# HGRN2 mixer: sigmoid denominators moved from the pool engine to the scalar engine, and the q path rescheduled on the vector and pool engines

A Trainium2 kernel in raw Bass, reviewed for correctness before it was run.

## The reference

~~~python
import jax, jax.numpy as jnp
from jax import lax
import numpy as np
D_MODEL = 1024
BATCH = 1
SEQ = 512
DEPTH = 2
N_MIXERS = 2
MEM_LEN = 256
EPS = 1e-6
HG_HEADS = 8
HG_DIM = D_MODEL // HG_HEADS
HG_WIDTH = HG_HEADS * HG_DIM
HG_CHUNK = 64
GM_CHUNK = 128
GM_GROUPS = 8
GM_WIDTH = 2 * D_MODEL
GM_GROUP_DIM = GM_WIDTH // GM_GROUPS
XA_HEADS = 4
XA_DIM = D_MODEL // XA_HEADS
XA_WIDTH = XA_HEADS * XA_DIM
D_FF = 2816
N_HGRN = (DEPTH + 1) // 2
N_GMLP = DEPTH // 2
HG_IN = 4 * HG_WIDTH + XA_WIDTH
GM_IN = 2 * GM_WIDTH + XA_WIDTH
kernel_name = "hybrid_hgrn2_gmlp_memory_macaron"
def rmsnorm(x, g):
    xf = x.astype(jnp.float32)
    y = xf * lax.rsqrt(jnp.mean(xf * xf, axis=-1, keepdims=True) + EPS)
    return (y * g.astype(jnp.float32)).astype(x.dtype)
def layernorm(x, g, b):
    xf = x.astype(jnp.float32)
    mu = jnp.mean(xf, axis=-1, keepdims=True)
    xc = xf - mu
    y = xc * lax.rsqrt(jnp.mean(xc * xc, axis=-1, keepdims=True) + EPS)
    return (y * g.astype(jnp.float32) + b.astype(jnp.float32)).astype(x.dtype)
def swiglu_ffn(h, w_in, w_out):
    gate, up = jnp.split(h @ w_in, 2, axis=-1)
    return (jax.nn.silu(gate) * up) @ w_out
def memory_attention(zq, mem_k, mem_v):
    B, T, _ = zq.shape
    q = zq.reshape(B, T, XA_HEADS, XA_DIM)
    s = jnp.einsum('bthd,bmhd->bhtm', q, mem_k).astype(jnp.float32) * (XA_DIM ** -0.5)
    p = jax.nn.softmax(s, axis=-1).astype(mem_v.dtype)
    o = jnp.einsum('bhtm,bmhd->bthd', p, mem_v)
    return o.reshape(B, T, XA_WIDTH)
def hgrn2_recurrence(q, k, v, log_f):
    B, T, H, Dk = q.shape
    Dv = v.shape[-1]
    n = T // HG_CHUNK
    def to_chunks(a):
        return a.reshape(B, n, HG_CHUNK, H, a.shape[-1]).transpose(1, 0, 3, 2, 4)
    qc, kc, vc, lc = to_chunks(q), to_chunks(k), to_chunks(v), to_chunks(log_f)
    causal = jnp.tril(jnp.ones((HG_CHUNK, HG_CHUNK), dtype=bool))
    def step(S, inp):
        qn, kn, vn, ln = inp
        b = jnp.cumsum(ln, axis=2)
        b_last = b[:, :, -1:, :]
        q_dec = qn * jnp.exp(b)
        k_inv = kn * jnp.exp(-b)
        a = jnp.einsum('bhtk,bhsk->bhts', q_dec, k_inv)
        a = jnp.where(causal, a, 0.0)
        o = jnp.einsum('bhts,bhsv->bhtv', a, vn) + jnp.einsum('bhtk,bhkv->bhtv', q_dec, S)
        S_new = jnp.exp(b_last[:, :, 0, :])[..., None] * S + jnp.einsum(
            'bhsk,bhsv->bhkv', kn * jnp.exp(b_last - b), vn)
        return S_new, o
    S0 = jnp.zeros((B, H, Dk, Dv), jnp.float32)
    _, o = lax.scan(step, S0, (qc, kc, vc, lc))
    return o.transpose(1, 0, 3, 2, 4).reshape(B, T, H, Dv)
def hgrn2_mixer(zq, zf, zi, zg, lb, gnorm_g):
    B, T, _ = zq.shape
    shp = (B, T, HG_HEADS, HG_DIM)
    q = jax.nn.silu(zq.astype(jnp.float32)).reshape(shp)
    lbh = lb.astype(jnp.float32).reshape(HG_HEADS, HG_DIM)
    f = lbh + (1.0 - lbh) * jax.nn.sigmoid(zf.astype(jnp.float32).reshape(shp))
    k = 1.0 - f
    v = zi.astype(jnp.float32).reshape(shp)
    o = hgrn2_recurrence(q, k, v, jnp.log(f))
    o = rmsnorm(o, gnorm_g) * jax.nn.silu(zg.astype(jnp.float32).reshape(shp))
    return o.reshape(B, T, HG_WIDTH).astype(zq.dtype)
def chunked_spatial_gating(zu, zv, ln_g, ln_b, w_s, b_s):
    B, T, _ = zu.shape
    n = T // GM_CHUNK
    u = jax.nn.gelu(zu, approximate=False)
    v = layernorm(jax.nn.gelu(zv, approximate=False), ln_g, ln_b)
    vc = v.reshape(B, n, GM_CHUNK, GM_GROUPS, GM_GROUP_DIM)
    causal = jnp.tril(jnp.ones((GM_CHUNK, GM_CHUNK), dtype=bool))
    w = jnp.where(causal[None], w_s, 0.0).astype(v.dtype)
    mixed = jnp.einsum('gts,bnsgc->bntgc', w, vc) + b_s.T.astype(v.dtype)[None, None, :, :, None]
    return u * mixed.reshape(B, T, GM_WIDTH)
def setup_inputs(seed: int = 0) -> dict:
    key = jax.random.key(seed)
    ks = iter(jax.random.split(key, 32))
    def nrm(shape, scale):
        return jax.random.normal(next(ks), shape, jnp.float32) * scale
    def gain(shape):
        return 1.0 + nrm(shape, 0.05)
    return {
        "x": nrm((BATCH, SEQ, D_MODEL), 1.0),
        "mem": nrm((BATCH, MEM_LEN, D_MODEL), 1.0),
        "mem_norm": gain((D_MODEL,)),
        "lb_logits": nrm((DEPTH + 1, HG_WIDTH), 0.1),
        "ffn1_norm": gain((DEPTH, D_MODEL)),
        "ffn1_w_in": nrm((DEPTH, D_MODEL, 2 * D_FF), D_MODEL ** -0.5),
        "ffn1_w_out": nrm((DEPTH, D_FF, D_MODEL), D_FF ** -0.5),
        "mix_norm": gain((DEPTH, D_MODEL)),
        "mem_w_kv": nrm((DEPTH, D_MODEL, 2 * XA_WIDTH), D_MODEL ** -0.5),
        "hgrn_w_in": nrm((N_HGRN, D_MODEL, HG_IN), D_MODEL ** -0.5),
        "hgrn_gnorm": gain((N_HGRN, HG_DIM)),
        "hgrn_w_out": nrm((N_HGRN, HG_WIDTH + XA_WIDTH, D_MODEL), (HG_WIDTH + XA_WIDTH) ** -0.5),
        "gmlp_w_in": nrm((N_GMLP, D_MODEL, GM_IN), D_MODEL ** -0.5),
        "gmlp_ln_g": gain((N_GMLP, GM_WIDTH)),
        "gmlp_ln_b": nrm((N_GMLP, GM_WIDTH), 0.02),
        "gmlp_w_s": nrm((N_GMLP, GM_GROUPS, GM_CHUNK, GM_CHUNK), GM_CHUNK ** -0.5),
        "gmlp_b_s": 1.0 + nrm((N_GMLP, GM_GROUPS, GM_CHUNK), 0.1),
        "gmlp_w_out": nrm((N_GMLP, GM_WIDTH + XA_WIDTH, D_MODEL), (GM_WIDTH + XA_WIDTH) ** -0.5),
        "ffn2_norm": gain((DEPTH, D_MODEL)),
        "ffn2_w_in": nrm((DEPTH, D_MODEL, 2 * D_FF), D_MODEL ** -0.5),
        "ffn2_w_out": nrm((DEPTH, D_FF, D_MODEL), D_FF ** -0.5),
        "final_norm": gain((D_MODEL,)),
    }
def reference(x, mem, mem_norm, lb_logits, ffn1_norm, ffn1_w_in, ffn1_w_out, mix_norm, mem_w_kv,
              hgrn_w_in, hgrn_gnorm, hgrn_w_out, gmlp_w_in, gmlp_ln_g, gmlp_ln_b, gmlp_w_s, gmlp_b_s,
              gmlp_w_out, ffn2_norm, ffn2_w_in, ffn2_w_out, final_norm):
    B, T, _ = x.shape
    M = mem.shape[1]
    mem_n = rmsnorm(mem, mem_norm)
    lower_bounds = jnp.cumsum(jax.nn.softmax(lb_logits.astype(jnp.float32), axis=0), axis=0)
    for i in range(DEPTH):
        x = x + 0.5 * swiglu_ffn(rmsnorm(x, ffn1_norm[i]), ffn1_w_in[i], ffn1_w_out[i])
        h = rmsnorm(x, mix_norm[i])
        mk, mv = jnp.split(mem_n @ mem_w_kv[i], 2, axis=-1)
        mk = mk.reshape(B, M, XA_HEADS, XA_DIM)
        mv = mv.reshape(B, M, XA_HEADS, XA_DIM)
        j = i // N_MIXERS
        if i % N_MIXERS == 0:
            z = h @ hgrn_w_in[j]
            zq, zf, zi, zg, zx = jnp.split(z, [HG_WIDTH, 2 * HG_WIDTH, 3 * HG_WIDTH, 4 * HG_WIDTH], axis=-1)
            o_mix = hgrn2_mixer(zq, zf, zi, zg, lower_bounds[i], hgrn_gnorm[j])
            w_out = hgrn_w_out[j]
        else:
            z = h @ gmlp_w_in[j]
            zu, zv, zx = jnp.split(z, [GM_WIDTH, 2 * GM_WIDTH], axis=-1)
            o_mix = chunked_spatial_gating(zu, zv, gmlp_ln_g[j], gmlp_ln_b[j], gmlp_w_s[j], gmlp_b_s[j])
            w_out = gmlp_w_out[j]
        o_mem = memory_attention(zx, mk, mv)
        x = x + jnp.concatenate([o_mix, o_mem], axis=-1) @ w_out
        x = x + 0.5 * swiglu_ffn(rmsnorm(x, ffn2_norm[i]), ffn2_w_in[i], ffn2_w_out[i])
    return rmsnorm(x, final_norm)
_drawn_inputs = setup_inputs
def setup_inputs(seed=0):
    import zlib
    import numpy as np
    out = dict(_drawn_inputs(seed))
    spreads = {}
    factors = {'mem_norm': 8.0,
     'lb_logits': 49.357,
     'gmlp_ln_g': 18.53,
     'gmlp_ln_b': 46.871,
     'hgrn_gnorm': 5.54,
     'gmlp_b_s': 6.622,
     'ffn2_norm': 6.035}
    for name, (base, spread) in spreads.items():
        noise = np.random.default_rng([zlib.crc32(name.encode()), seed]).standard_normal(out[name].shape)
        drawn = base * np.exp(spread * noise) if base else spread * noise
        out[name] = __import__('jax').numpy.asarray(drawn.astype(out[name].dtype))
    for name, factor in factors.items():
        out[name] = (out[name] * factor).astype(out[name].dtype)
    return out
~~~

## The kernel before

This version passed the check below.

Parts that the change does not touch are left out, as marked.

~~~python
from contextlib import ExitStack
import numpy as np
import concourse.bass as bass
from concourse import mybir
from concourse.alu_op_type import AluOpType as ALU
F32 = mybir.dt.float32
F32R = mybir.dt.float32r
I32 = mybir.dt.int32
ACT = mybir.ActivationFunctionType
AX_X = mybir.AxisListType.X
P = 128
EPS = 1e-6
D = 1024
DB = D // P
T = 512
MEM = 256
MB = MEM // P
FF = 2816
FB = FF // P
HEADS = 8
CHUNK = 64
NCH = T // CHUNK
TB = T // P
GW = 2048
GB = GW // P
GROUPS = 8
XH = 4
XSCALE = 256 ** -0.5
KU = 8
LANES = 4
VECTORS = (("mem_norm", DB), ("ffn1_norm", 2 * DB), ("mix_norm", 2 * DB), ("ffn2_norm", 2 * DB),
           ("final_norm", DB), ("lb_logits", 3 * DB), ("hgrn_gnorm", 1), ("gmlp_ln_g", GB), ("gmlp_ln_b", GB))
ROWS = {}
# ... lines 34 to 37 left out
NROWS = _at
# ... lines 39 to 50 left out
def hybrid_trunk(nc, a, out):
# ... lines 52 to 58 left out
    LAST_QUAD = Phase.quad
# ... lines 60 to 66 left out
    OUT_ROWS = {"ffn_out": [(0, 0, 8), (8, 8, 8), (16, 16, FB - 16)],
                "hgrn_out": [(8, 16, 8), (0, 0, 8)],
                "gmlp_out": [(16, 16, 8), (0, 0, 8), (8, 8, 8)]}
    GAINS = [ROWS["ffn1_norm"], ROWS["mix_norm"], ROWS["ffn2_norm"],
             ROWS["ffn1_norm"] + DB, ROWS["mix_norm"] + DB, ROWS["ffn2_norm"] + DB, ROWS["final_norm"]]
    k_scratch = nc.dram_tensor("k_scratch", (32, P, MEM), F32).ap()
    v_scratch = nc.dram_tensor("v_scratch", (32, P, MEM), F32).ap()
    with ExitStack() as ctx:
        def sb(name, shape, dt=F32):
            return ctx.enter_context(nc.sbuf_tensor(name, shape, dt))
        sems = {}
        def sem(name):
            if name not in sems:
                sems[name] = ctx.enter_context(nc.semaphore(name))
            return sems[name]
        x = sb("x", [P, DB, T])
        with nc.sbuf_tensor("raw", [P, LANES, KU, P], F32) as raw:
# ... lines 84 to 86 left out
        ident = sb("ident", [P, P])
        ones = sb("ones", [P, P])
        vecs = sb("vecs", [P, NROWS])
        rstd = sb("rstd", [P, T])
# ... lines 91 to 96 left out
        with nc.sbuf_tensor("h_hi", [P, DB, T], F32R) as h_hi, nc.sbuf_tensor("h_lo", [P, DB, T], F32R) as h_lo:
# ... lines 98 to 100 left out
        with nc.sbuf_tensor("act_hi", [P, 24, T], F32R) as act_hi, nc.sbuf_tensor("act_lo", [P, 24, T], F32R) as act_lo:
            pass
        work = sb("work", [P, 48, T])
        acc = [ctx.enter_context(nc.psum_tensor(f"acc{i}", [P, T], F32)) for i in range(LANES)]
        mix = [ctx.enter_context(nc.psum_tensor(f"mix{i}", [P, T], F32)) for i in range(4)]
# ... lines 106 to 115 left out
        def loop(eng, lo, hi, body):
            if hi - lo == 1:
                body(lo)
            else:
                with eng.Fori(lo, hi) as it:
                    body(it)
        def stand_alone(eng):
            eng.sem_inc(sem("wait_passed"), 1)
        def ahead(q, j):
# ... lines 125 to 138 left out
        class Attention:
# ... lines 140 to 190 left out
            def vector(self, dve, s):
# ... lines 192 to 197 left out
                if s % 2 == 1 and s >= 3 and (s - 3) // 2 < XH:
# ... lines 199 to 204 left out
                    dve.wait_ge(sem("max_done"), 2 * (n + 1))
                    dve.tensor_scalar(neg, mx, -XSCALE, None, ALU.mult).then_inc(sem("neg_max_ready"), 1)
                if s % 2 == 1 and s >= 5 and (s - 5) // 2 < XH:
                    h = (s - 5) // 2
# ... lines 209 to 214 left out
                if s % 2 == 1 and s >= 3 and (s - 3) // 2 < XH:
                    n = XH * self.layer + (s - 3) // 2
                    dve.wait_ge(sem("exp_done"), TB * (n + 1))
                    dve.reciprocal(inv, tot).then_inc(sem("inv_ready"), 1)
                    dve.wait_ge(sem("inv_ready"), n + 1)
                    for tb in range(TB):
                        dve.tensor_scalar(self.p[:, tb, :], self.p[:, tb, :], inv[:, tb:tb + 1], None,
                                          ALU.mult).then_inc(sem("p_ready"), 1)
            def scalar(self, act, s):
# ... lines 224 to 230 left out
                if s % 2 == 1 and s >= 3 and (s - 3) // 2 < XH:
# ... lines 232 to 236 left out
                    for tb in range(TB):
                        act.activation(self.p[:, tb, :], mix[tb // 2][:, (tb % 2) * MEM:(tb % 2 + 1) * MEM], ACT.Exp,
                                       bias=small[:, 4 + tb:5 + tb], scale=XSCALE,
                                       accum_out=small[:, 8 + tb:9 + tb]).then_inc(sem("exp_done"), 1)
                if s % 2 == 0 and s >= 4 and (s - 4) // 2 < XH:
# ... lines 242 to 248 left out
        class Hgrn:
            def __init__(self, phase):
                self.ph = phase
                (self.q, self.k, self.b, self.eb, self.enb, self.qdec, self.kinv,
                 self.khat) = (work[:, 8 + i, :] for i in range(8))
                self.vT, self.sg, self.khat_t, self.v_t, self.a_m = (work[:, 32 + i, :] for i in range(5))
# ... lines 255 to 260 left out
            def tensor(self, pe, h, j, finish):
                n = h - 1
                pairs = [slice(P * i, P * (i + 1)) for i in range(TB)]
                if j == 0:
                    if finish:
                        pe.wait_ge(sem("state_done"), (NCH - 1) * n)
                    else:
                        pe.wait_ge(sem("o_mem_lo"), 2 * XH)
                    pe.wait_ge(acc_read, self.ph.g0 + 2 * XH + LANES * h - 1)
                    for c in pairs:
                        m = pe.transpose(mix[3][:, c], self.vT[:, c], ident[:])
                    m.then_inc(sem("v_turned"), 1)
                    pe.wait_ge(sem("qdec_ready"), 2 * (n + 1))
                    if finish:
                        pe.wait_ge(sem("o_log"), n)
                    for i, c in enumerate(pairs):
                        m = pe.matmul(mix[2][:, c], self.kinv[:, c], self.qdec[:, c], start=True, stop=True)
                    m.then_inc(sem("a_done"), 1)
                    pe.wait_ge(sem("khat_ready"), n + 1)
                    for c in pairs:
                        m = pe.transpose(mix[0][:, c], self.khat[:, c], ident[:])
                    m.then_inc(sem("khat_turned"), 1)
                if j == 1:
                    pe.wait_ge(sem("khat_t_ready"), n + 1)
                    pe.wait_ge(sem("v_t_ready"), n + 1)
                    for c in range(NCH - 1):
                        half, cols = slice(CHUNK * (c % 2), CHUNK * (c % 2 + 1)), pairs[c // 2]
                        bank = mix[3 * (c % 2)]
                        m = pe.matmul(bank[:, P * (c // 2):P * (c // 2 + 1)], self.khat_t[half, cols],
                                      self.v_t[half, cols], start=True, stop=True)
                    m.then_inc(sem("kv_done"), 1)
                    pe.wait_ge(sem("a_masked"), n + 1)
                    if finish:
                        pe.wait_ge(sem("o_scaled"), n)
                    for i, c in enumerate(pairs):
                        pe.matmul(mix[1][:, c], self.v_t[:, c], self.a_m[:, c], start=(i == 0), stop=False,
                                  skip_group_check=True)
                if j == 2:
                    pe.wait_ge(sem("state_done"), (NCH - 1) * (n + 1))
                    for c in range(1, NCH):
                        cols = slice(CHUNK * c, CHUNK * (c + 1))
                        m = pe.matmul(mix[1][:, cols], self.state[:, P * (c - 1):P * c], self.qdec[:, cols],
                                      start=False, stop=(c == NCH - 1), skip_group_check=True)
                    m.then_inc(sem("o_done"), 1)
                if j == 3:
                    pe.wait_ge(sem("o_squared"), n + 1)
                    pe.matmul(mix[2][:], ones[:], tmp[:, 4, :], start=True, stop=True).then_inc(sem("oss_done"), 1)
            def unit_of(self, h, j):
                return LANES * (self.ph.q0 + 2 + h) + j
            def vector(self, dve, h, j, own, mixer, finish):
                n = h - 1
                if j == 0:
                    if mixer:
                        dve.wait_ge(sem("khat_ready"), n + 1)
                        dve.wait_ge(unit_done, self.unit_of(h, 0))
                        dve.tensor_tensor(tmp[:, 2, :], acc[3][:], rstd[:], ALU.mult).then_inc(acc_read, 1)
                    if finish:
                        dve.wait_ge(sem("o_rstd"), n)
                        dve.scalar_tensor_tensor(tmp[:, 5, :], mix[1][:], vecs[:, ROWS["hgrn_gnorm"]:ROWS["hgrn_gnorm"] + 1],
                                                 tmp[:, 5, :], ALU.mult, ALU.mult).then_inc(sem("o_scaled"), 1)
                    if own:
                        dve.wait_ge(unit_done, self.unit_of(h, 1))
                        dve.tensor_tensor(tmp[:, 0, :], acc[0][:], rstd[:], ALU.mult).then_inc(acc_read, 1)
                    if mixer:
                        dve.wait_ge(sem("a_done"), n + 1)
                        stand_alone(dve)
                        dve.copy_predicated(self.a_m, self.mask, mix[2][:]).then_inc(sem("a_masked"), 1)
                        dve.wait_ge(sem("g_den"), n + 1)
                        dve.reciprocal(tmp[:, 3, :], tmp[:, 3, :]).then_inc(sem("g_sig"), 1)
                    if finish:
                        dve.wait_ge(sem("o_hi"), n)
                        dve.tensor_tensor(act_lo[:, h - 2, :], tmp[:, 4, :], f32(act_hi[:, h - 2, :]),
                                          ALU.subtract).then_inc(sem("o_lo"), 1)
                if j == 1 and own:
                    dve.wait_ge(sem("q_den"), h + 1)
                    dve.reciprocal(tmp[:, 1, :], tmp[:, 1, :]).then_inc(sem("q_sig"), 1)
                if j == 2:
                    if own:
                        dve.wait_ge(unit_done, self.unit_of(h, 2))
                        if mixer:
                            dve.wait_ge(sem("g_ready"), n + 1)
                        dve.tensor_tensor(tmp[:, 2, :], acc[1][:], rstd[:], ALU.mult).then_inc(acc_read, 1)
                    if mixer:
                        dve.wait_ge(sem("kv_done"), n + 1)
                        for c in range(NCH - 1):
                            dst = self.state[:, P * c:P * (c + 1)]
                            kv_c = mix[3 * (c % 2)][:, P * (c // 2):P * (c // 2 + 1)]
                            if c == 0:
                                dve.tensor_copy(dst, kv_c).then_inc(sem("state_done"), 1)
                            else:
                                dve.wait_ge(sem("state_done"), (NCH - 1) * n + c)
                                dve.scalar_tensor_tensor(dst, self.state[:, P * (c - 1):P * c], self.decay[:, c:c + 1],
                                                         kv_c, ALU.mult, ALU.add).then_inc(sem("state_done"), 1)
                    if own:
                        lb, one_less = bass.ds(24 + h, 1), bass.ds(32 + h, 1)
                        dve.wait_ge(sem("f_den"), h + 1)
                        dve.reciprocal(tmp[:, 3, :], tmp[:, 3, :]).then_inc(sem("f_sig"), 1)
                        dve.wait_ge(sem("f_sig"), h + 1)
                        dve.tensor_scalar(tmp[:, 3, :], tmp[:, 3, :], small[:, one_less], small[:, lb], ALU.mult,
                                          ALU.add).then_inc(sem("f_ready"), 1)
                if j == 3 and own:
                    dve.wait_ge(unit_done, self.unit_of(h, 3))
                    dve.tensor_tensor(self.vT, acc[2][:], rstd[:], ALU.mult).then_inc(acc_read, 1)
                    dve.wait_ge(sem("logf_ready"), h + 1)
                    dve.tensor_tensor_scan(self.b, self.restart, tmp[:, 2, :], 0.0, ALU.mult,
                                           ALU.add).then_inc(sem("b_ready"), 1)
                    dve.wait_ge(sem("b_ready"), h + 1)
                    b3 = self.b.rearrange("p (c t) -> p c t", t=CHUNK)
                    dve.tensor_tensor(tmp[:, 2, :].rearrange("p (c t) -> p c t", t=CHUNK),
                                      b3[:, :, CHUNK - 1:CHUNK].to_broadcast([P, NCH, CHUNK]), b3,
                                      ALU.subtract).then_inc(sem("rest_ready"), 1)
                    dve.wait_ge(sem("eb_ready"), h + 1)
                    dve.tensor_copy(self.decay.rearrange("p (c o) -> p c o", o=1),
                                    self.eb.rearrange("p (c t) -> p c t", t=CHUNK)[:, :, CHUNK - 1:CHUNK]).then_inc(sem("decay_ready"), 1)
            def scalar(self, act, h, j, own, mixer, finish):
                n = h - 1
                g_at = self.ph.g0 + 2 * XH + LANES * h
                if j == 0:
                    if finish:
                        act.wait_ge(sem("oss_done"), n)
                        act.activation(tmp[:, 5, :], mix[2][:], ACT.Ln, bias=small[:, 40:41],
                                       scale=1.0 / P).then_inc(sem("o_log"), 1)
                        act.wait_ge(sem("o_log"), n)
                        act.activation(tmp[:, 5, :], tmp[:, 5, :], ACT.Exp, scale=-0.5).then_inc(sem("o_rstd"), 1)
                    if mixer:
                        act.wait_ge(acc_read, g_at)
                        act.activation(tmp[:, 3, :], tmp[:, 2, :], ACT.Exp, scale=-1.0).then_inc(sem("g_exp"), 1)
                    if own:
                        act.wait_ge(acc_read, g_at + 1)
                        act.activation(tmp[:, 1, :], tmp[:, 0, :], ACT.Exp, scale=-1.0).then_inc(sem("q_exp"), 1)
                    if mixer:
                        act.wait_ge(sem("v_turned"), n + 1)
                        act.activation(self.v_t, mix[3][:], ACT.Copy).then_inc(sem("v_t_ready"), 1)
                        act.wait_ge(sem("khat_turned"), n + 1)
                        act.activation(self.khat_t, mix[0][:], ACT.Copy).then_inc(sem("khat_t_ready"), 1)
                    if finish:
                        act.wait_ge(sem("o_gated"), n)
                        act.activation(act_hi[:, h - 2, :], tmp[:, 4, :], ACT.Copy).then_inc(sem("o_hi"), 1)
                if j == 2 and own:
                    act.wait_ge(acc_read, g_at + 2)
                    act.activation(tmp[:, 3, :], tmp[:, 2, :], ACT.Exp, scale=-1.0).then_inc(sem("f_exp"), 1)
                    act.wait_ge(sem("f_ready"), h + 1)
                    act.activation(tmp[:, 2, :], tmp[:, 3, :], ACT.Ln).then_inc(sem("logf_ready"), 1)
                if j == 3:
                    if mixer:
                        act.wait_ge(sem("o_done"), n + 1)
                        if finish:
                            act.wait_ge(sem("o_lo"), n)
                        act.activation(tmp[:, 4, :], mix[1][:], ACT.Square).then_inc(sem("o_squared"), 1)
                    if own:
                        act.wait_ge(sem("b_ready"), h + 1)
                        act.activation(self.eb, self.b, ACT.Exp).then_inc(sem("eb_ready"), 1)
                        act.activation(self.enb, self.b, ACT.Exp, scale=-1.0).then_inc(sem("enb_ready"), 1)
                        act.wait_ge(sem("rest_ready"), h + 1)
                        act.activation(tmp[:, 2, :], tmp[:, 2, :], ACT.Exp).then_inc(sem("rest_exp"), 1)
            def pool(self, pool, h, j, own, mixer, finish):
                n = h - 1
                if j == 0:
                    if mixer:
                        pool.wait_ge(sem("g_exp"), n + 1)
                        stand_alone(pool)
                        pool.tensor_scalar(tmp[:, 3, :], tmp[:, 3, :], 1.0, None, ALU.add).then_inc(sem("g_den"), 1)
                    if finish:
                        pool.wait_ge(sem("g_ready"), n)
                        pool.wait_ge(sem("o_scaled"), n)
                        pool.tensor_tensor(tmp[:, 4, :], tmp[:, 5, :], self.sg, ALU.mult).then_inc(sem("o_gated"), 1)
                    if own:
                        pool.wait_ge(sem("q_exp"), h + 1)
                        stand_alone(pool)
                        pool.tensor_scalar(tmp[:, 1, :], tmp[:, 1, :], 1.0, None, ALU.add).then_inc(sem("q_den"), 1)
                    if mixer:
                        pool.wait_ge(sem("g_sig"), n + 1)
                        if finish:
                            pool.wait_ge(sem("o_gated"), n)
                        pool.tensor_tensor(self.sg, tmp[:, 2, :], tmp[:, 3, :], ALU.mult).then_inc(sem("g_ready"), 1)
                if j == 1 and own:
                    pool.wait_ge(sem("q_sig"), h + 1)
                    pool.tensor_tensor(self.q, tmp[:, 0, :], tmp[:, 1, :], ALU.mult).then_inc(sem("q_ready"), 1)
                if j == 2 and own:
                    pool.wait_ge(sem("f_exp"), h + 1)
                    stand_alone(pool)
                    pool.tensor_scalar(tmp[:, 3, :], tmp[:, 3, :], 1.0, None, ALU.add).then_inc(sem("f_den"), 1)
                    pool.wait_ge(sem("f_ready"), h + 1)
                    stand_alone(pool)
                    pool.tensor_scalar(self.k, tmp[:, 3, :], -1.0, 1.0, ALU.mult, ALU.add).then_inc(sem("k_ready"), 1)
                if j == 3 and own:
                    if mixer:
                        pool.wait_ge(sem("o_done"), n + 1)
                    pool.wait_ge(sem("k_ready"), h + 1)
                    pool.wait_ge(sem("eb_ready"), h + 1)
                    pool.wait_ge(sem("q_ready"), h + 1)
                    pool.tensor_tensor(self.qdec, self.q, self.eb, ALU.mult).then_inc(sem("qdec_ready"), 1)
                    pool.wait_ge(sem("enb_ready"), h + 1)
                    pool.tensor_tensor(self.kinv, self.k, self.enb, ALU.mult).then_inc(sem("qdec_ready"), 1)
                    pool.wait_ge(sem("rest_exp"), h + 1)
                    pool.tensor_tensor(self.khat, self.k, tmp[:, 2, :], ALU.mult).then_inc(sem("khat_ready"), 1)
        class Gmlp:
            def __init__(self, phase):
                self.ph = phase
                self.w_raw = pair[:].rearrange("p b (k s) -> p (b k) s", s=P)
                self.w_turned = pair[:].rearrange("p b (k s) -> p (b k) s", s=P)
                self.row_sums = sq[:].rearrange("p b (k s) -> p (b k) s", s=P)
                self.mean_var = small[:, 48:56].rearrange("p (n z) -> p n z", z=2)
                self.v_rstd = small[:, 56:60]
            def setup_pool(self, pool):
                pool.wait_ge(sem("o_lo"), HEADS)
                pool.wait_ge(sem("b_ready"), HEADS)
                pool.dma_start(self.w_raw, a["gmlp_w_s"][0].rearrange("g t s -> t g s")).then_inc(sem("ws_loaded"), 16)
                pool.dma_start(bs_all[:], a["gmlp_b_s"][0:1].to_broadcast([P, GROUPS, P])).then_inc(sem("bs_loaded"), 16)
                pool.wait_ge(sem("ws_loaded"), 16)
                pool.affine_select(out=self.w_raw, in_=self.w_raw, compare_op=ALU.is_ge, fill=0.0, base=0,
                                   pattern=[[0, GROUPS], [-1, P]], channel_multiplier=1).then_inc(sem("ws_masked"), 1)
            def setup_tensor(self, pe, s):
                if s == 1:
                    pe.wait_ge(sem("ws_masked"), 1)
                    for g in range(GROUPS):
                        m = pe.transpose(mix[g // 4][:, P * (g % 4):P * (g % 4 + 1)], self.w_raw[:, g, :], ident[:])
                    m.then_inc(sem("ws_turned"), 1)
                if s == 2:
                    pe.wait_ge(sem("wt_ready"), 2)
                    for b in range(2):
                        m = pe.matmul(mix[2 + b][:], ones[:], pair[:, b, :], start=True, stop=True)
                    m.then_inc(sem("row_sums_done"), 1)
                if s == 3:
                    pe.wait_ge(sem("row_sums_ready"), 2)
            def setup_vector(self, dve, s):
                if s == 2:
                    dve.wait_ge(sem("ws_turned"), 1)
                    for b in range(2):
                        dve.tensor_copy(pair[:, b, :], mix[b][:]).then_inc(sem("wt_ready"), 1)
                if s == 3:
                    dve.wait_ge(sem("row_sums_done"), 1)
                    for b in range(2):
                        dve.tensor_copy(sq[:, b, :], mix[2 + b][:]).then_inc(sem("row_sums_ready"), 1)
            def v_tensor(self, pe, it, j, first=False):
                if first and j == 0:
                    return
                c = LANES * it + j
                b = (j - 1) % 2
                pe.wait_ge(sem("v_gelu"), c)
                if not first or j == 3:
                    pe.wait_ge(sem("v_stored"), c - 2)
                for n in range(TB):
                    m = pe.transpose(mix[b][:, P * n:P * (n + 1)], tmp[:, b, P * n:P * (n + 1)], ident[:])
                m.then_inc(sem("v_blk_turned"), 1)
            def v_vector(self, dve, it, j, first=False):
                c = LANES * it + j
                if not (first and j == 0):
                    b = (j - 1) % 2
                    dve.wait_ge(unit_done, LANES * (self.ph.q0 + 2) + c)
                    if not first or j == 3:
                        dve.wait_ge(sem("v_blk_turned"), c - 2)
                    dve.tensor_tensor(tmp[:, b, :], acc[(j - 1) % LANES][:], rstd[:], ALU.mult).then_inc(acc_read, 1)
            def v_stats(self, dve, it, j):
# ... lines 515 to 519 left out
            def v_stats_end(self, dve):
# ... lines 521 to 523 left out
                dve.wait_ge(sem("v_aggr"), TB)
                dve.tensor_scalar(self.v_rstd.rearrange("p (n z) -> p n z", z=1), self.mean_var[:, :, 1:2], EPS, None,
                                  ALU.add).then_inc(sem("v_var"), 1)
                dve.wait_ge(sem("v_std"), 1)
                dve.reciprocal(self.v_rstd, self.v_rstd).then_inc(sem("v_rstd"), 1)
            def v_scalar(self, act, it, j, first=False):
                c = LANES * it + j
# ... lines 531 to 568 left out
            def mix_vector(self, dve, bt, j):
# ... lines 570 to 574 left out
                dve.scalar_tensor_tensor(q_row[:], self.row_sums[:, g, :], vecs[:, bass.ds(ROWS["gmlp_ln_b"] + m, 1)],
                                         bs_all[:, g, :], ALU.mult, ALU.add).then_inc(sem("q_row_ready"), 1)
                dve.wait_ge(sem("q_row_ready"), m + 1)
                dve.wait_ge(sem("mixing_done"), m + 1)
                t = tmp[:, 4 + j % 2, :]
                dve.scalar_tensor_tensor(t.rearrange("p (n t) -> p n t", n=TB),
                                         mix[j % 2][:].rearrange("p (n t) -> p n t", n=TB),
                                         vecs[:, bass.ds(ROWS["gmlp_ln_g"] + m, 1)],
                                         q_row[:].rearrange("p (o t) -> p o t", o=1).to_broadcast([P, TB, P]),
                                         ALU.mult, ALU.add).then_inc(sem("mixed_ready"), 1)
                dve.wait_ge(sem("mix_hi"), m + 1)
                dve.tensor_tensor(act_lo[:, m, :], t, f32(act_hi[:, m, :]), ALU.subtract).then_inc(sem("mix_lo"), 1)
# ... lines 587 to 606 left out
        def _(sp):
            for mb in range(MB):
                sp.dma_start(mem_raw[:, mb, :], a["mem"][0, mb * P:(mb + 1) * P, :]).then_inc(sem(f"mem_loaded{mb}"), 16)
            def load(q, j, src, nkb=KU, fresh=False):
                if not fresh:
                    sp.wait_ge(unit_done, LANES * q + j - 3)
                    stand_alone(sp)
                sp.dma_start(raw[:, j, 0:nkb, :], src).then_inc(w_loaded[j], 16)
            def cols(block):
# ... lines 616 to 665 left out
        def _(pe):
# ... lines 667 to 684 left out
            def turn_x(u):
# ... lines 686 to 691 left out
                m.then_inc(sem("x_turned"), 1)
            def unit(q, j, operands, bank, start, stop, each=None):
                pe.wait_ge(w_lo_ready, LANES * q + j + 1)
                last = len(operands) - 1
# ... lines 696 to 713 left out
            def kv_body(it, first=False):
                for j in range(LANES):
# ... lines 716 to 719 left out
                    if not first:
                        pe.wait_ge(acc_read, LANES * it + j - 3)
                    unit(it, j, mem_parts, acc[j][:, 0:MEM], True, True, mem_block if first and j == 0 else None)
                    if first and j == 1:
                        turn_vectors()
# ... lines 725 to 735 left out
            def in_unit(ph, s, it, j, first=False):
                def each(i):
                    pe.wait_ge(h_lo_ready, DB * s + i + 1)
                pe.wait_ge(acc_read, ph.g0 + LANES * it + j - 3)
                unit(ph.q0 + it, j, h_parts, acc[j][:], True, True, each if first and j == 0 else None)
                if first and j == 0:
                    if s == 0:
                        pe.wait_ge(sem("v_staged"), 32)
                    pe.wait_ge(sq_sum_ready, DB * (s + 1))
                    pe.matmul(mix[3][:], ones[:], sq_sum, start=True, stop=True).then_inc(ss_done, 1)
            s = n_ffn = 0
            for i, (kind, ph) in enumerate(phases):
# ... lines 748 to 787 left out
                else:
                    rows = OUT_ROWS[kind]
                    def body(it, beside=None):
                        for r, (_, a0, nkb) in enumerate(rows):
                            parts = [(act_hi[:, a0 + k, :], act_lo[:, a0 + k, :]) for k in range(nkb)]
                            for g in range(LANES):
# ... lines 794 to 804 left out
                                unit(ph.q0 + len(rows) * it + r, g, parts, acc[g][:], r == 0, r == len(rows) - 1,
                                     each if g == 0 and (beside is not None or kind == "ffn_out") else None)
                                if beside and r == 0:
                                    beside(g)
# ... lines 809 to 838 left out
            for tb in range(TB):
                m = pe.matmul(acc[0][:, tb:tb + 1], sq_sum[:, tb * P:(tb + 1) * P], ones[:, 0:1], start=True, stop=True)
            m.then_inc(ss_done, 1)
        @block.vector
        def _(dve):
# ... lines 844 to 854 left out
            for kb in range(DB):
                dve.wait_ge(sem("mem_turned"), kb // 2 + 1)
                g = ROWS["mem_norm"] + kb
                dve.tensor_scalar(mem_g[:, kb, :], mix[kb // 2][:, (kb % 2) * MEM:(kb % 2 + 1) * MEM], vecs[:, g:g + 1],
                                  None, ALU.mult).then_inc(sem("mem_gained"), 1)
                if kb == 3:
                    lo(0, 0)
# ... lines 862 to 866 left out
            dve.wait_ge(sem("mem_squared"), MB)
            dve.tensor_scalar(mss, mss, 1.0 / D, EPS, ALU.mult, ALU.add).then_inc(sem("mem_var"), 1)
            dve.wait_ge(sem("mem_std"), 1)
            dve.reciprocal(mss, mss).then_inc(sem("mem_rstd"), 1)
            dve.wait_ge(sem("mem_rstd"), 1)
            for mb in range(MB):
                dve.tensor_scalar(tmp[:, 5, mb * P:(mb + 1) * P], ones[:], mss[:, mb:mb + 1], None,
                                  ALU.mult).then_inc(sem("mem_rstd_wide"), 1)
            lo(0, 2)
# ... lines 876 to 882 left out
            def lower_bounds():
# ... lines 884 to 891 left out
                dve.wait_ge(sem("lb_exp"), 1)
                dve.tensor_tensor(top, e[0], e[1], ALU.add).then_inc(sem("lb_step"), 1)
                dve.wait_ge(sem("lb_step"), 3)
                dve.tensor_tensor(top, top, e[2], ALU.add).then_inc(sem("lb_step"), 1)
                dve.wait_ge(sem("lb_step"), 4)
                dve.reciprocal(top, top).then_inc(sem("lb_step"), 1)
                dve.wait_ge(sem("lb_step"), 5)
                dve.tensor_tensor(small[:, 24:32], e[0], top, ALU.mult).then_inc(sem("lb_step"), 1)
                dve.wait_ge(sem("lb_step"), 6)
                dve.tensor_scalar(small[:, 32:40], small[:, 24:32], -1.0, 1.0, ALU.mult, ALU.add).then_inc(sem("lb_step"), 1)
                dve.wait_ge(sem("lb_step"), 7)
            def gained(s, m_, t):
                g = GAINS[s] + m_
                dve.tensor_scalar(t, x[:, m_, :], vecs[:, bass.ds(g, 1)], None, ALU.mult).then_inc(xg_ready, 1)
            def h_rest(s, m_, t):
                dve.wait_ge(h_hi_ready, DB * s + m_ + 1)
# ... lines 908 to 934 left out
            def norm_stats(s):
                dve.wait_ge(ss_done, s + 1)
                dve.tensor_scalar(rstd[:], mix[3][:], 1.0 / D, EPS, ALU.mult, ALU.add).then_inc(var_ready, 1)
                dve.wait_ge(std_ready, s + 1)
                dve.reciprocal(rstd[:], rstd[:]).then_inc(rstd_ready, 1)
                dve.wait_ge(rstd_ready, s + 1)
            s = n_ffn = 0
            for i, (kind, ph) in enumerate(phases):
# ... lines 943 to 1027 left out
                else:
# ... lines 1029 to 1032 left out
                    final = s == len(in_phases)
                    def body(it, beside=None, last=False):
                        def take(g):
                            m_, t = LANES * it + g, tmp[:, 4 + g % 2, :]
                            dve.wait_ge(unit_done, LANES * (ph.q0 + nr * it + nr - 1) + g + 1)
                            dve.scalar_tensor_tensor(x[:, m_, :], acc[g][:], scale, x[:, m_, :], ALU.mult,
                                                     ALU.add).then_inc(acc_read, 1)
                            dve.wait_ge(acc_read, ph.g0 + m_ + 1)
                            if final and m_ >= 2:
# ... lines 1042 to 1080 left out
            dve.wait_ge(ss_done, s + 1)
            dve.tensor_scalar(fin, acc[0][:, 0:TB], 1.0 / D, EPS, ALU.mult, ALU.add).then_inc(var_ready, 1)
            dve.wait_ge(std_ready, s + 1)
            dve.reciprocal(fin, fin).then_inc(rstd_ready, 1)
            dve.wait_ge(rstd_ready, s + 1)
            dve.wait_ge(sem("out_staged"), DB)
            for tb in (0, 2):
                dve.tensor_scalar(out_rows[:, tb, :], out_rows[:, tb, :], fin[:, tb:tb + 1], None,
                                  ALU.mult).then_inc(sem("rows_by_vector"), 1)
        @block.scalar
        def _(act):
# ... lines 1092 to 1142 left out
            for i, (kind, ph) in enumerate(phases):
# ... lines 1144 to 1216 left out
                else:
                    nr = len(OUT_ROWS[kind])
                    s += 1
                    final = s == len(in_phases)
                    def body(it, beside=None, last=False):
                        def take(g):
                            m_, t = LANES * it + g, tmp[:, 4 + g % 2, :]
# ... lines 1224 to 1251 left out
                    elif kind == "gmlp_out":
                        gm = mixes[i - 1][1]
                        body(0, lambda u: gm.mix_scalar(act, 3, u - 1) if 1 <= u <= LANES else None)
                        body(1)
                    else:
# ... lines 1257 to 1270 left out
        def _(pool):
            pool.memset(ident[:], 0.0).then_inc(sem("consts"), 1)
            pool.memset(ones[:], 1.0).then_inc(sem("consts"), 1)
            pool.wait_ge(sem("consts"), 2)
            pool.affine_select(out=ident[:], in_=ident[:], compare_op=ALU.not_equal, fill=1.0, base=0,
# ... lines 1276 to 1291 left out
            pool.wait_ge(sem("masks"), 4)
            late = m4[:, :, CHUNK:P]
            pool.affine_select(out=late, in_=late, compare_op=ALU.is_ge, fill=0, base=-CHUNK,
                               pattern=[[0, TB], [0, CHUNK]], channel_multiplier=1).then_inc(sem("masks"), 1)
            pool.memset(restart.rearrange("p (c t) -> p c t", t=CHUNK)[:, :, 0:1], 0.0).then_inc(sem("masks"), 1)
            def squares(s, m_, source, count):
                pool.wait_ge(source, count)
# ... lines 1299 to 1301 left out
                pool.wait_ge(sq_ready, DB * s + m_ + 1)
                pool.tensor_tensor(sq_sum, sq_sum, sq_one, ALU.add).then_inc(sq_sum_ready, 1)
            def store_k(q, j):
                pool.wait_ge(acc_read, LANES * q + j + 1)
                stand_alone(pool)
                pool.dma_start(k_scratch[LANES * q + j], tmp[:, j, 0:MEM]).then_inc(sem(f"k_stored{j}"), 16)
            def store_v(q, j):
                pool.wait_ge(sem("v_staged"), LANES * q + j + 1)
                stand_alone(pool)
                pool.dma_start(v_scratch[LANES * q + j], tmp[:, j, MEM:2 * MEM]).then_inc(sem(f"kv_stored{j}"), 16)
            def kv_body(it, first=False):
# ... lines 1313 to 1325 left out
            for i, (kind, ph) in enumerate(phases):
# ... lines 1327 to 1347 left out
                elif not kind.endswith("_in"):
# ... lines 1349 to 1351 left out
                    pool.wait_ge(ss_done, s)
                    pool.wait_ge(sem("sq_zeroed"), s - 1) if s > 1 else None
                    if kind == "gmlp_out":
                        pool.wait_ge(sem("mix_lo"), GB)
# ... lines 1356 to 1362 left out
_INS = ["x", "mem", "mem_norm", "lb_logits", "ffn1_norm", "ffn1_w_in", "ffn1_w_out", "mix_norm", "mem_w_kv",
        "hgrn_w_in", "hgrn_gnorm", "hgrn_w_out", "gmlp_w_in", "gmlp_ln_g", "gmlp_ln_b", "gmlp_w_s", "gmlp_b_s",
        "gmlp_w_out", "ffn2_norm", "ffn2_w_in", "ffn2_w_out", "final_norm"]
_OUTS = [((1, T, D), "float32")]
def kernel(**inputs):
# ... lines 1368 to 1371 left out
    for name in _INS:
        arr = np.ascontiguousarray(inputs[name])
        arrays[f"in_{name}_dram"] = arr
        args[name] = nc.dram_tensor(f"in_{name}_dram", arr.shape, mybir.dt.from_np(arr.dtype),
                                    kind="ExternalInput").ap()
    outs = []
    for i, (shape, dtype) in enumerate(_OUTS):
        dt = mybir.dt.from_np(np.dtype(dtype))
        outs.append(nc.dram_tensor(f"out_{i}_dram", shape, dt, kind="ExternalOutput").ap())
# ... lines 1381 to 1384 left out
~~~

## The change

The change takes the three "1 + exp(-z)" additions off the pool engine. The scalar engine now does them as `ACT.Identity` with `bias=ones[:, 0:1]`, right after each Exp. The query sigmoid and its product move from step 1 to the end of step 3, so `kinv` and `khat` are formed first and `q` and `qdec` last. The vector engine takes the gate reciprocal before the masked copy of the scores, and a new wait on `q_ready` protects the query's scratch rows, which now live longer.

~~~diff
--- before.py
+++ after.py
@@ -318,23 +318,22 @@
                         dve.wait_ge(sem("o_rstd"), n)
                         dve.scalar_tensor_tensor(tmp[:, 5, :], mix[1][:], vecs[:, ROWS["hgrn_gnorm"]:ROWS["hgrn_gnorm"] + 1],
                                                  tmp[:, 5, :], ALU.mult, ALU.mult).then_inc(sem("o_scaled"), 1)
                     if own:
+                        if mixer:
+                            dve.wait_ge(sem("q_ready"), n + 1)
                         dve.wait_ge(unit_done, self.unit_of(h, 1))
                         dve.tensor_tensor(tmp[:, 0, :], acc[0][:], rstd[:], ALU.mult).then_inc(acc_read, 1)
                     if mixer:
+                        dve.wait_ge(sem("g_den"), n + 1)
+                        dve.reciprocal(tmp[:, 3, :], tmp[:, 3, :]).then_inc(sem("g_sig"), 1)
                         dve.wait_ge(sem("a_done"), n + 1)
                         stand_alone(dve)
                         dve.copy_predicated(self.a_m, self.mask, mix[2][:]).then_inc(sem("a_masked"), 1)
-                        dve.wait_ge(sem("g_den"), n + 1)
-                        dve.reciprocal(tmp[:, 3, :], tmp[:, 3, :]).then_inc(sem("g_sig"), 1)
                     if finish:
                         dve.wait_ge(sem("o_hi"), n)
                         dve.tensor_tensor(act_lo[:, h - 2, :], tmp[:, 4, :], f32(act_hi[:, h - 2, :]),
                                           ALU.subtract).then_inc(sem("o_lo"), 1)
-                if j == 1 and own:
-                    dve.wait_ge(sem("q_den"), h + 1)
-                    dve.reciprocal(tmp[:, 1, :], tmp[:, 1, :]).then_inc(sem("q_sig"), 1)
                 if j == 2:
                     if own:
                         dve.wait_ge(unit_done, self.unit_of(h, 2))
                         if mixer:
@@ -370,9 +369,12 @@
                                       b3[:, :, CHUNK - 1:CHUNK].to_broadcast([P, NCH, CHUNK]), b3,
                                       ALU.subtract).then_inc(sem("rest_ready"), 1)
                     dve.wait_ge(sem("eb_ready"), h + 1)
                     dve.tensor_copy(self.decay.rearrange("p (c o) -> p c o", o=1),
-                                    self.eb.rearrange("p (c t) -> p c t", t=CHUNK)[:, :, CHUNK - 1:CHUNK]).then_inc(sem("decay_ready"), 1)
+                                    self.eb.rearrange("p (c t) -> p c t",
+                                                      t=CHUNK)[:, :, CHUNK - 1:CHUNK]).then_inc(sem("decay_ready"), 1)
+                    dve.wait_ge(sem("q_den"), h + 1)
+                    dve.reciprocal(tmp[:, 1, :], tmp[:, 1, :]).then_inc(sem("q_sig"), 1)
             def scalar(self, act, h, j, own, mixer, finish):
                 n = h - 1
                 g_at = self.ph.g0 + 2 * XH + LANES * h
                 if j == 0:
@@ -384,11 +386,15 @@
                         act.activation(tmp[:, 5, :], tmp[:, 5, :], ACT.Exp, scale=-0.5).then_inc(sem("o_rstd"), 1)
                     if mixer:
                         act.wait_ge(acc_read, g_at)
                         act.activation(tmp[:, 3, :], tmp[:, 2, :], ACT.Exp, scale=-1.0).then_inc(sem("g_exp"), 1)
+                        act.wait_ge(sem("g_exp"), n + 1)
+                        act.activation(tmp[:, 3, :], tmp[:, 3, :], ACT.Identity, bias=ones[:, 0:1]).then_inc(sem("g_den"), 1)
                     if own:
                         act.wait_ge(acc_read, g_at + 1)
                         act.activation(tmp[:, 1, :], tmp[:, 0, :], ACT.Exp, scale=-1.0).then_inc(sem("q_exp"), 1)
+                        act.wait_ge(sem("q_exp"), h + 1)
+                        act.activation(tmp[:, 1, :], tmp[:, 1, :], ACT.Identity, bias=ones[:, 0:1]).then_inc(sem("q_den"), 1)
                     if mixer:
                         act.wait_ge(sem("v_turned"), n + 1)
                         act.activation(self.v_t, mix[3][:], ACT.Copy).then_inc(sem("v_t_ready"), 1)
                         act.wait_ge(sem("khat_turned"), n + 1)
@@ -398,8 +404,10 @@
                         act.activation(act_hi[:, h - 2, :], tmp[:, 4, :], ACT.Copy).then_inc(sem("o_hi"), 1)
                 if j == 2 and own:
                     act.wait_ge(acc_read, g_at + 2)
                     act.activation(tmp[:, 3, :], tmp[:, 2, :], ACT.Exp, scale=-1.0).then_inc(sem("f_exp"), 1)
+                    act.wait_ge(sem("f_exp"), h + 1)
+                    act.activation(tmp[:, 3, :], tmp[:, 3, :], ACT.Identity, bias=ones[:, 0:1]).then_inc(sem("f_den"), 1)
                     act.wait_ge(sem("f_ready"), h + 1)
                     act.activation(tmp[:, 2, :], tmp[:, 3, :], ACT.Ln).then_inc(sem("logf_ready"), 1)
                 if j == 3:
                     if mixer:
@@ -415,46 +423,33 @@
                         act.activation(tmp[:, 2, :], tmp[:, 2, :], ACT.Exp).then_inc(sem("rest_exp"), 1)
             def pool(self, pool, h, j, own, mixer, finish):
                 n = h - 1
                 if j == 0:
-                    if mixer:
-                        pool.wait_ge(sem("g_exp"), n + 1)
-                        stand_alone(pool)
-                        pool.tensor_scalar(tmp[:, 3, :], tmp[:, 3, :], 1.0, None, ALU.add).then_inc(sem("g_den"), 1)
                     if finish:
                         pool.wait_ge(sem("g_ready"), n)
                         pool.wait_ge(sem("o_scaled"), n)
                         pool.tensor_tensor(tmp[:, 4, :], tmp[:, 5, :], self.sg, ALU.mult).then_inc(sem("o_gated"), 1)
-                    if own:
-                        pool.wait_ge(sem("q_exp"), h + 1)
-                        stand_alone(pool)
-                        pool.tensor_scalar(tmp[:, 1, :], tmp[:, 1, :], 1.0, None, ALU.add).then_inc(sem("q_den"), 1)
                     if mixer:
                         pool.wait_ge(sem("g_sig"), n + 1)
                         if finish:
                             pool.wait_ge(sem("o_gated"), n)
                         pool.tensor_tensor(self.sg, tmp[:, 2, :], tmp[:, 3, :], ALU.mult).then_inc(sem("g_ready"), 1)
-                if j == 1 and own:
-                    pool.wait_ge(sem("q_sig"), h + 1)
-                    pool.tensor_tensor(self.q, tmp[:, 0, :], tmp[:, 1, :], ALU.mult).then_inc(sem("q_ready"), 1)
                 if j == 2 and own:
-                    pool.wait_ge(sem("f_exp"), h + 1)
-                    stand_alone(pool)
-                    pool.tensor_scalar(tmp[:, 3, :], tmp[:, 3, :], 1.0, None, ALU.add).then_inc(sem("f_den"), 1)
                     pool.wait_ge(sem("f_ready"), h + 1)
                     stand_alone(pool)
                     pool.tensor_scalar(self.k, tmp[:, 3, :], -1.0, 1.0, ALU.mult, ALU.add).then_inc(sem("k_ready"), 1)
                 if j == 3 and own:
                     if mixer:
                         pool.wait_ge(sem("o_done"), n + 1)
                     pool.wait_ge(sem("k_ready"), h + 1)
-                    pool.wait_ge(sem("eb_ready"), h + 1)
-                    pool.wait_ge(sem("q_ready"), h + 1)
-                    pool.tensor_tensor(self.qdec, self.q, self.eb, ALU.mult).then_inc(sem("qdec_ready"), 1)
                     pool.wait_ge(sem("enb_ready"), h + 1)
                     pool.tensor_tensor(self.kinv, self.k, self.enb, ALU.mult).then_inc(sem("qdec_ready"), 1)
                     pool.wait_ge(sem("rest_exp"), h + 1)
                     pool.tensor_tensor(self.khat, self.k, tmp[:, 2, :], ALU.mult).then_inc(sem("khat_ready"), 1)
+                    pool.wait_ge(sem("q_sig"), h + 1)
+                    pool.tensor_tensor(self.q, tmp[:, 0, :], tmp[:, 1, :], ALU.mult).then_inc(sem("q_ready"), 1)
+                    pool.wait_ge(sem("q_ready"), h + 1)
+                    pool.tensor_tensor(self.qdec, self.q, self.eb, ALU.mult).then_inc(sem("qdec_ready"), 1)
         class Gmlp:
             def __init__(self, phase):
                 self.ph = phase
                 self.w_raw = pair[:].rearrange("p b (k s) -> p (b k) s", s=P)
~~~

## The check

The check is the build for the chip, then a run in the instruction-level simulator with its race detector on. The run must end, and the outputs must be finite and agree with the reference within bounds. The ways it can end:

A. it passes
B. a data race: two accesses to the same memory (SBUF, PSUM or DRAM) that nothing orders, a PSUM bank conflict among them
C. a semaphore race: a wait that different increments can meet, or an increment or clear that is not ordered with a wait and can change what the wait sees
D. deadlock or hang: instructions wait on each other for ever, whether the build finds the cycle, the simulator stops, or the run times out
E. NaN or inf turns up in an output or on the way
F. wrong values: finite, but they differ from the reference by more than the check allows
G. a read of memory that was never written or still holds another tile's data, or an access out of bounds
H. the build refuses the kernel: no space, an operand or instruction that the hardware rules do not allow, or a check of the builder such as low-precision accumulation
I. the chip stops the program with an error

## The review, before the run

The riskiest effect is that `khat_ready` no longer implies that `q` and `qdec` are finished. Each place that leaned on it needs another order.

**`tmp[:, 0, :]`.** Vector writes it at j=0, and pool's q product now reads it at j=3. For h≥1 the new `dve.wait_ge(sem("q_ready"), n + 1)` precedes the write. Head 0 posts count 1 and h=1 waits for 1; h=7 waits for 7. h=8 is not `own`, so it neither writes nor waits.

**`tmp[:, 1, :]`.** Scalar overwrites it after `act.wait_ge(acc_read, g_at + 1)`. The increment reaching that count is vector's `acc[0]` read, which follows the `q_ready` wait. The order of `acc_read` increments (`acc[3]`, then `acc[0]`) is unchanged, so the counts hold.

**Longer life of rows 0 and 1 at h=0.** They now stay live through j=3, beside the tail of memory attention, whose code is partly left out. `Gmlp.v_vector` uses the same two rows in the corresponding slots beside the same `Attention` class, so attention should not hold them there. This place deserves the least trust.

**`eb`, read after write.** Pool dropped its `eb_ready` wait before `qdec`. It now waits for `q_sig` h+1. Vector issues that reciprocal after its own `eb_ready` h+1 wait, so the order is transitive.

**`eb`, write after read.** Scalar rewrites `eb` for head h after `o_done` n+1. PE posts that after waiting for `qdec_ready` 2(n+1), which includes the previous `qdec`.

**`q`, `qdec`, `kinv`, `khat`, `enb`.** Pool rewrites `q`, `qdec`, `kinv` and `khat` after `o_done` n+1, when PE has consumed the previous head. Scalar's `enb` write also follows that wait. The RAW from `q` to `qdec` on pool has `pool.wait_ge(sem("q_ready"), h + 1)`, which the Trainium skill's GPSIMD Engine Reference calls for whenever data crosses Q7 cores.

**`qdec_ready`.** It still gets two pool increments per head, now `kinv` then `qdec`. The shown wait is 2(n+1), which needs both.

**`tmp[:, 2, :]`.** Vector's overwrite waits for `khat_ready`, posted by the last reader. Safe.

**`tmp[:, 3, :]`.** Gate chain: g_exp, g_den, g_sig, then pool's product. Vector waits for `g_ready` before writing the next `tmp[:, 2, :]`, and scalar's f_exp waits for that through `acc_read`. The f chain ends with scalar's Ln and pool's `k`; `k_ready` and `rest_exp`, which scalar posts after its Ln, are awaited before `khat`, so the next g_exp comes after both readers. Each in-place Identity has a wait on its own Exp's semaphore.

**`k`.** Pool now waits only for `f_ready`, which follows f_sig, f_den and f_exp. Old readers are covered through `khat_ready` and vector's j=0 wait.

**Deadlock.**
- Vector at (h, 0) waits for `q_ready` h. Pool needs `q_sig` h, which vector already issued at (h-1, 3).
- `q_sig` needs `q_den`, which scalar issued at (h-1, 0).
- Taking `g_den` before `a_done` is harmless. `g_den` needs `acc_read` g_at and, on finishing heads, `oss_done` n, which PE posts at (h-1, 3).
- `a_done` needs `qdec`, `kinv` and `o_log`, none of which waits on later vector work.
- PE waits longer for `qdec`, but it closes no cycle.

**PSUM.** `copy_predicated` reads `mix[2]` later. PE's next write there waits for `o_squared`, which follows `o_done` and hence `a_masked`. `acc[0]` is read later, but PE's reuse is counted by `acc_read`.

**Operands and numerics.** The bias is an fp32 [128, 1] column of `ones`, memset at the start and never seen rewritten. Vector waits for `vecs_turned`, which PE posts after its wait for `consts`, and scalar's `acc_read` waits are met by later vector increments, so scalar is ordered after the memset. The skill's ScalarE: Activation LUTs page gives func(scale·in + bias) in fp32 and lists identity among the filler functions of every set. The value is the same 1 + exp as before.

**Symbolic counts.** The new waits use h+1 and n+1, as existing waits in the same loop bodies do.

Chances: A 91%, B 4%, C 1%, D 1%, E 0.5%, F 1%, G 0.5%, H 0.7%, I 0.3%.

Forecast: A.

## The result

The version passed the check.

## Which parts matter

Each of these was run through the same check:

- the change without its part at lines 328 to 336 (from `dve.wait_ge(sem("g_den"), n + 1)`) of the kernel before: failed with a data race ("RaceCondition: Single-core race (core 0) / READ(tmp) without proper synchronization with prior op WRITE(tmp) which is DVE instruction #372, but this READ is only synchronized with DVE instructions through #370. / Prior Instruction I-8182 : DVE Reciprocal wait:S[q_den]>=1 out=[dt.float32@tmp_set+512:[[3072, 128], [1, 512]]] in=[dt.float32@tmp_set+512:[[3072, 128], [1, 512]]]  update:S[q_sig]++1")
- the change without its part at lines 374 to 388 (from `self.eb.rearrange("p (c t) -> p c t", t=CHUNK)[:, :, CHUNK - 1:CHUNK])`) of the kernel before: deadlocked ("DeadlockException: Deadlock detected! / simulate(): machine quiescent with 44 timeline(s) still parked — deadlock: /   core 0 I-10431: parked on SemWait { wait: SyncWait { sync_type: semaphore, id: 107, ant_name: Some("acc_read"), wait_mode: sem_ge_imm, wait_value: Some(97), wait_reg: None }, receive_overhead_ns: 8 }")
- the change without its part at lines 436 to 457 (from `if j == 1 and own:`) of the kernel before: failed with a data race ("RaceCondition: Single-core race (core 0) / READ(tmp) without proper synchronization with prior op WRITE(tmp) which is Pool instruction #125, but this READ is only synchronized with Pool instructions through #120. / Prior Instruction I-11734 :  PL TensorScalarPtr out=[dt.float32@tmp_set+1536:[[3072, 128], [1, 512]]] in=[dt.float32@tmp_set+1536:[[3072, 128], [1, 512]], 1] op0=AluOpType.add reverse0=False op1=AluOpType.bypass reverse1=False apply_transpose=False is_tensor_scalar_addr=False is_scalar_tensor_tensor=False is_tensor_tensor_scan=False negate_sec")

## Why

The version passed, and three runs with one part left out failed. In two of those the tool text names a semaphore or an operation that fits the review's chains; the third fits them by arithmetic.

**One reciprocal per sigmoid.** The part at lines 328 to 336 only deletes: the old late `g_sig` reciprocal and the old `if j == 1 and own:` block that posts `q_sig`. Left out, the old `q_sig` reciprocal stays beside the new one at the end of j=3. Pool's `pool.wait_ge(sem("q_sig"), h + 1)` can then be met by the first, while the second still writes the same row. The report fits: the unsynchronised write is a `DVE Reciprocal` with `wait:S[q_den]>=1` that updates `q_sig`, at `tmp_set+512`, which is row 1. In the passing version one reciprocal per head posts `q_sig`, so the count identifies the writer.

**The new place of `q_sig`.** The part at lines 374 to 388 adds the `q_sig` reciprocal at j=3 and, by its line range, apparently also scalar's `g_den` Identity. Without it nothing posts `q_sig`, nor, if that Identity goes too, `g_den`; in code order vector meets its `q_ready` wait before its `g_den` wait. In code order, pool's wait for `q_sig` 1 is at head 0, j=3, ahead of its first `q_ready` post. Vector's wait for `q_ready` 1 is at head 1, j=0, after its `acc[3]` read and before its `acc[0]` read. Pool therefore waits for a post that never comes, and vector waits for pool. The parked wait on `acc_read` 97 fits scalar's `act.wait_ge(acc_read, g_at + 1)` at head 1 if `g0` is 32 + 44 + 8 = 84, because `g_at` is then 84 + 8 + 4 = 96. The phase table is left out, so this is arithmetic and not a reading of the log.

**One addition per denominator.** The part at lines 436 to 457 removes pool's `f_den` addition and moves the q product. Left out, pool and scalar both add 1 to `tmp[:, 3, :]` and both post `f_den`. Pool's addition also comes after its old j=1 wait on `q_sig`, which vector now posts only at j=3, after it has posted `f_sig` and `f_ready`. The report names that write: a Pool `TensorScalarPtr` with `op0=AluOpType.add` at `tmp_set+1536`, row 3. The reader is not named; pool's own `k` operation is one candidate, since `f_ready` no longer implies that pool's addition is done.

**Places without a run of their own.**
- `tmp[:, 0, :]` is now read by pool after `khat_ready` is posted, so vector's `khat_ready` wait no longer protects it. `dve.wait_ge(sem("q_ready"), n + 1)` does. Its removal was not run, and whether the left-out order of PE's units would cover it by `unit_done` is open.
- `tmp[:, 1, :]`: scalar's `acc_read` wait for `g_at + 1` comes after that same `q_ready` wait on vector.
- `eb`: pool's `eb_ready` wait is gone, but `q_sig` is issued by vector after its own `dve.wait_ge(sem("eb_ready"), h + 1)`. Moving the reciprocal above that wait would remove this order; pool's `enb_ready` and `rest_exp` waits, which scalar posts after its `eb` activation, would remain (not run).
- `q` to `qdec` on pool has `pool.wait_ge(sem("q_ready"), h + 1)`. Its removal was not run.
- `qdec_ready` still gets two posts per head, and PE waits for `2 * (n + 1)`, so the swapped order of `kinv` and `qdec` does not matter.

The numbers stay right because Identity with a bias of ones gives the same 1 + exp. Rows 0 and 1 live longer at head 0 beside the attention tail. That code is partly left out, so only the clean run vouches for them.

## On a chip

No chip run is shown, so the pass leaves open both the numerics and the timing on silicon. The skill's page on ScalarE activation tables describes Exp as a piecewise cubic with a per-function error bound; that the move saves time rests on nothing shown.

## The review in hindsight

The forecast was right. The step that decided it was the opening one: `khat_ready` no longer implies that `q` and `qdec` are finished, so each user of that implication was traced again. That led to the `q_ready` wait for row 0, the `acc_read` chain for row 1, and `q_sig` standing in for the dropped `eb_ready` wait.

The deadlock walk was also sound. It placed `q_sig` at (h-1, 3) on vector ahead of the `q_ready` wait at (h, 0), and the run without the new `q_sig` reciprocal deadlocked.

One thin point remains. The claim that attention leaves rows 0 and 1 alone was argued by analogy with `Gmlp.v_vector`, not from a line, and the review marked it as the place deserving the least trust. The review also did not state that each old producer must disappear when its replacement arrives, which is what two of the runs turned on.

## What to carry to other kernels

When an operation moves to another engine or another step, check that the old copy is gone and that its semaphore still gets as many posts per trip as its waits count on. A second producer can let a waiter pass early, and showed up here as a race; a missing producer showed up here as a deadlock. When an operation moves behind a post that used to follow it, list every wait on that post that relied on the old order, and for each buffer that lost its cover find another order that holds or add a wait.
